# A change to a kernel

A Trainium2 kernel in raw Bass. Each change is traced through the code before it is run; then its result is given, and at the end why.

## The inputs

From the reference program:

~~~python
D_MODEL = 1024
BATCH = 1
SEQ = 256
DEPTH = 1
D_MIX = D_MODEL
D_POOL = D_MIX // 2
POOL_WINDOWS = (2, 4, 8, 16)
N_POOL_GROUPS = len(POOL_WINDOWS)
POOL_GROUP = D_POOL // N_POOL_GROUPS
D_ATTN = D_MIX - D_POOL
HEAD_DIM = 64
N_HEADS = D_ATTN // HEAD_DIM
DILATED_PATTERNS = ((128, 1), (512, 4), (2048, 16))
Q_BLOCK = 128
N_EXPERTS = 32
TOP_K = 4
D_EXPERT = D_MODEL
SWIGLU_LIMIT = 7.0
SWIGLU_ALPHA = 1.702
EPS = 1e-5
NEG_INF = -1e30
kernel_name = 'hybrid_pool_dilated_attn_moe'
_drawn_inputs = setup_inputs
def setup_inputs(seed: int = 0) -> dict:
    key = jax.random.key(seed)
    ks = jax.random.split(key, 14)
    f32 = jnp.float32
    d_in = D_POOL + 3 * D_ATTN
    nrm = lambda k, shape, scale: jax.random.normal(k, shape, f32) * scale
    return {
        'x': nrm(ks[0], (BATCH, SEQ, D_MODEL), 1.0),
        'g_mix': 1.0 + nrm(ks[1], (DEPTH, D_MODEL), 0.02),
        'w_in': nrm(ks[2], (DEPTH, D_MODEL, d_in), D_MODEL ** -0.5),
        'w_pool': nrm(ks[3], (DEPTH, N_POOL_GROUPS, POOL_GROUP, POOL_GROUP), POOL_GROUP ** -0.5),
        'pool_scale': 1.0 + nrm(ks[4], (DEPTH, D_POOL), 0.02),
        'w_out': nrm(ks[5], (DEPTH, D_MIX, D_MODEL), D_MIX ** -0.5),
        'g_ffn': 1.0 + nrm(ks[6], (DEPTH, D_MODEL), 0.02),
        'w_router': nrm(ks[7], (DEPTH, D_MODEL, N_EXPERTS), D_MODEL ** -0.5),
        'b_router': nrm(ks[8], (DEPTH, N_EXPERTS), 0.01),
        'w_gu': nrm(ks[9], (DEPTH, N_EXPERTS, D_MODEL, 2 * D_EXPERT), D_MODEL ** -0.5),
        'b_gu': nrm(ks[10], (DEPTH, N_EXPERTS, 2 * D_EXPERT), 0.01),
        'w_down': nrm(ks[11], (DEPTH, N_EXPERTS, D_EXPERT, D_MODEL), D_EXPERT ** -0.5),
        'b_down': nrm(ks[12], (DEPTH, N_EXPERTS, D_MODEL), 0.01),
        'g_final': 1.0 + nrm(ks[13], (D_MODEL,), 0.02),
    }
def setup_inputs(seed=0):
    import zlib
    import numpy as np
    out = dict(_drawn_inputs(seed))
    spreads = {}
    factors = {'b_gu': 8.0, 'b_down': 8.0, 'g_final': 2.745}
    for name, (base, spread) in spreads.items():
        noise = np.random.default_rng([zlib.crc32(name.encode()), seed]).standard_normal(out[name].shape)
        drawn = base * np.exp(spread * noise) if base else spread * noise
        out[name] = __import__('jax').numpy.asarray(drawn.astype(out[name].dtype))
    for name, factor in factors.items():
        out[name] = (out[name] * factor).astype(out[name].dtype)
    return out
~~~

## The kernel

This version passes the check below. Parts that the changes do not touch are left out, as marked.

~~~python
from contextlib import ExitStack
import concourse.bass as bass
import numpy as np
from concourse import mybir
F32 = mybir.dt.float32
F32R = mybir.dt.float32r
I32 = mybir.dt.int32
U32 = mybir.dt.uint32
ALU = mybir.AluOpType
ACT = mybir.ActivationFunctionType
AX = mybir.AxisListType
P = 128
T, D = 256, 1024
TT = T // P
DC = D // P
DP = 512
DA = 512
# ... lines 18 to 25 left out
N_IN = DP + 3 * DA
# ... lines 27 to 29 left out
GU_U, DN_U = 4, 2
# ... lines 31 to 37 left out
for _name, _w in (("ident", P), ("earlier", P), ("ones", P), ("slots", SLOTS), ("experts", E),
# ... lines 39 to 42 left out
def constants():
# ... lines 44 to 48 left out
    put("ident", np.eye(P))
# ... lines 50 to 62 left out
def hybrid_layer(nc, x, g_mix, w_in, w_pool, pool_scale, w_out, g_ffn, w_router, b_router,
                 w_gu, b_gu, w_down, b_down, g_final, consts, out):
    KB = 1024
    with ExitStack() as ctx:
# ... lines 67 to 71 left out
        def at(name, shape, dt, off):
            size = 4
            for s in shape[1:]:
                size *= s
            assert off + size <= arena_bytes, (name, off, size)
            return nc.alloc_sbuf_tensor_at(name, shape, dt, offset=base + off)
# ... lines 78 to 80 left out
        acc = at("acc", [P, TT, D], F32, 160 * KB)
# ... lines 82 to 94 left out
        h2 = at("h2", [P, TT, D], F32, 184 * KB)
        disp = at("disp", [P, TT, 2, SLOTS], F32, 192 * KB + 256)
        gated = at("gated", [P, TT, 2, 2, SLOTS], F32, 193 * KB + 256)
        gfin = at("gfin", [P, D], F32, 48 * KB)
        outs = at("outs", [P, TT, D], F32, 52 * KB)
        junk3 = [at(f"junk3{t}", [P, D], F32, (184 + 4 * t) * KB) for t in range(TT)]
# ... lines 101 to 113 stand in the diff
        diag = at("diag", [P, TT, P], F32, 184 * KB)
        vecs = at("vecs", [2 * DC + 4, P], F32, 196 * KB + 256)
        mixh = [at("mixh0", [P, DC // 2, T], F32R, 168 * KB), at("mixh1", [P, DC // 2, T], F32R, 176 * KB)]
        mixl = [at("mixl0", [P, DC // 2, T], F32R, 172 * KB), at("mixl1", [P, DC // 2, T], F32R, 180 * KB)]
        pooled = at("pooled", [P, 4, T], F32, 64 * KB)
        wpool = at("wpool", [P, 4, P], F32, 68 * KB)
# ... lines 120 to 129 left out
        junk2 = [at(f"junk2{t}", [P, D], F32, (192 * KB + 256, 188 * KB)[t]) for t in range(TT)]
# ... lines 131 to 133 left out
        top = [0]
        def small(name, shape, dt=F32):
# ... lines 136 to 138 left out
            top[0] += (size + 31) // 32 * 32
            return at(name, shape, dt, top[0] - (size + 31) // 32 * 32)
        top[0] = 197 * KB + 4 * TT * H * (HD + 1)
# ... lines 142 to 156 left out
        top[0] = 197 * KB
# ... lines 158 to 175 left out
        assert top[0] <= 197 * KB + 4 * TT * H * (HD + 1)
        ps = ctx.enter_context(nc.psum_tensor("ps", [P, 8, 512], F32))
        GU = (0, 2)
        Y = (4, 5)
        M = (6, 7)
        ATT = (6, 7, 4, 5)
        def c_(name, rows=P):
            lo, hi = _AT[name]
            return cst[0:rows, lo:hi]
# ... lines 185 to 187 left out
        half_used = sem("half_used")
# ... lines 189 to 195 left out
        down_loaded = [[sem(f"down_loaded{h}{u}") for u in range(DN_U)] for h in range(2)]
# ... lines 197 to 203 left out
        wout_high, wout_low, half_projected = sem("wout_high"), sem("wout_low"), sem("half_projected")
# ... lines 205 to 208 left out
        squares, inv_ready, rstd_ready, scaled = sem("squares"), sem("inv_ready"), sem("rstd_ready"), sem("scaled")
# ... lines 210 to 212 left out
        win_high, win_low, ymix_dve = (
            [sem(f"win_high{h}") for h in range(2)], [sem(f"win_low{h}") for h in range(2)], sem("ymix_dve"))
        diag_ready, rsb_turned, rsb_ready = sem("diag_ready"), sem("rsb_turned"), sem("rsb_ready")
        q_summed, u_summed, k_summed = sem("q_summed"), sem("u_summed"), sem("k_summed")
# ... lines 217 to 224 left out
        half_added, wrt_scaled = sem("half_added"), sem("wrt_scaled")
        projected, h2_turned, h2T_act, h2T_dve, logits = (
            sem("projected"), sem("h2_turned"), sem("h2T_act"), sem("h2T_dve"), sem("logits"))
# ... lines 228 to 237 left out
        first_disp, disp_ready, gated_ready, gathered, xT_ready = (
            sem("first_disp"), sem("disp_ready"), sem("gated_ready"), sem("gathered"), sem("xT_ready"))
        pair_copied, disp_turned, dispT_ready = sem("pair_copied"), sem("disp_turned"), sem("dispT_ready")
        scattered, added, pair_taken = sem("scattered"), sem("added"), sem("pair_taken")
# ... lines 242 to 257 left out
        def _(sp):
            sp.dma_start(cst[:, 0:P], consts[:, 0:P]).then_inc(ident_loaded, 16)
            def load_x(b):
                cols = slice(b * 2 * P, (b + 1) * 2 * P)
                sp.dma_start(acc[:, :, cols], x[0, :, cols].rearrange("(t p) n -> p t n", p=P)).then_inc(x_loaded[b], 16)
            load_x(0)
            sp.dma_start(win[0][0][:, 0:DA], w_in[0, 0:P, DP:DP + DA]).then_inc(q_loaded, 16)
            sp.dma_start(win[0][0][:, DA:HALF], w_in[0, 0:P, DP + DA:DP + 2 * DA]).then_inc(win_loaded[0][0], 16)
            for h in range(2):
                for c in range(1 - h, DC):
                    if h == 0:
                        sp.dma_start(win[0][c][:, :], w_in[0, c * P:(c + 1) * P, DP:DP + 2 * DA]).then_inc(
# ... lines 270 to 274 left out
                    if h == 0 and c < DC // 2:
                        load_x(c)
                    if h == 0 and c == 5:
                        sp.dma_start(cst[:, P:N_CONST], consts[:, P:N_CONST]).then_inc(const_loaded, 16)
            sp.dma_start(wrt[:], w_router[0].rearrange("(c p) e -> p c e", p=P)).then_inc(router_loaded, 16)
# ... lines 280 to 288 stand in the diff
                sp.dma_start(dst, src).then_inc(gu_loaded[half][u], 16)
            def load_gu_piece(e, k, s, loaded):
                src = w_gu[0, bass.ds(e, 1), 4 * (k // 2) * P:4 * (k // 2 + 1) * P, :].rearrange("a (p r) n -> p (a r) n", r=4)
                sp.dma_start(raw[:, s], src[:, 2 * (k % 2):2 * (k % 2) + 2, :]).then_inc(loaded[k], 16)
            def load_halves(e, s):
# ... lines 294 to 298 left out
            def load_down(e, u, s, loaded):
                src = w_down[0, bass.ds(e, 1), :, :].rearrange("a (p r) n -> p (a r) n", r=8)
                sp.dma_start(raw[:, s].rearrange("p b (r n) -> p (b r) n", r=2),
                             src[:, 4 * u:4 * u + 4, :]).then_inc(loaded[u], 16)
            def load_pieces(e, u, s):
                src = w_down[0, bass.ds(e, 1), :, :].rearrange("a (p r) n -> p (a r) n", r=8)
                for v in range(2):
                    sp.dma_start(raw[:, s, v, :].rearrange("p (r n) -> p r n", r=2),
# ... lines 307 to 319 stand in the diff
            load_gu_piece(1, 0, 4, second_loaded)
# ... lines 321 to 329 stand in the diff
            triples = sp.snap(sp.value_load(further[0:1, 0:1], min_val=0, max_val=MORE) + 4)
            def free(i, k):
                before = PRE_U + k - RAW
                sp.wait_ge(unit_used, i * ITER_U + (before if isinstance(i, int) and i == 0 and before < 4 else before + 1))
            def iteration(j, third, last=False, small=None, small_next=None):
# ... lines 335 to 350 left out
                def down(e, u, k, loaded):
                    free(i, k)
                    load_down(e, u, at_(k), loaded)
                k = GU_U
                if j is not None:
                    down(a, 1, k + 1, down_loaded[0])
# ... lines 357 to 364 left out
                else:
                    for u in range(DN_U):
                        down(a + 1, u, k + u, down_loaded[1])
                if not last:
                    gate_up(nxt + 1, ITER_U, 1, small_next)
                    down(nxt, 0, ITER_U + GU_U, down_loaded[0])
# ... lines 371 to 383 left out
            sp.dma_start(gfin[:], g_final.rearrange("(a n) -> a n", a=1).broadcast_to([P, D])).then_inc(gfin_loaded, 16)
# ... lines 385 to 391 left out
        def _(pool):
# ... lines 393 to 407 left out
            for g, w in enumerate(WINDOWS):
                ins = pool.tensor_tensor(pooled[:, g, 0:PAD], window_sums(g)[:, PAD:2 * PAD],
                                         c_("invcount")[:, g * PAD:(g + 1) * PAD], ALU.mult)
# ... lines 411 to 419 left out
        def _(act):
# ... lines 421 to 424 left out
            act.activation(scrap[:, 0:1], c_("ident")[:, 0:1], ACT.Sqrt)
            def win_part(h, c):
                act.wait_ge(win_loaded[h][c], 16)
                act.activation(winh[h][c][:, :], win[h][c][:, :], ACT.Copy).then_inc(win_high[h], 1)
            def turned_high(b):
                act.wait_ge(x_turned, b + 1)
                for c in (2 * b, 2 * b + 1):
                    ins = act.activation(hTh[:, c, :], ps[:, b, (c % 2) * T:(c % 2 + 1) * T], ACT.Copy,
# ... lines 433 to 437 left out
            act.activation(winh[0][0][:, 0:DA], win[0][0][:, 0:DA], ACT.Copy).then_inc(win_high[0], 1)
            act.wait_ge(win_loaded[0][0], 16)
            act.activation(winh[0][0][:, DA:HALF], win[0][0][:, DA:HALF], ACT.Copy).then_inc(win_high[0], 1)
# ... lines 441 to 450 left out
            for t in range(TT):
                act.activation(junk[t][:], acc[:, t, :], ACT.Square, accum_out=ssq[:, t:t + 1]).then_inc(squares, 1)
# ... lines 453 to 458 left out
            act.activation(scrap[:, 1:2], c_("ident")[:, 0:1], ACT.Exp)
            act.wait_ge(q_summed, 1)
            act.activation(qT[:].rearrange("p c t -> p (c t)"), ps[:, 6:8, :].rearrange("p a b -> p (a b)"),
                           ACT.Copy).then_inc(q_ready, 1)
            for c in range(6, DC):
                win_part(1, c)
# ... lines 465 to 471 stand in the diff
            def exps(tile, sm):
                act.wait_ge(max_ready, tile + 1)
                for s in range(H):
                    ins = act.activation(sm[:, s, :], sm[:, s, :], ACT.Exp, bias=nmx[:, tile, s:s + 1],
                                         accum_out=den[:, tile, s:s + 1])
# ... lines 477 to 479 left out
            def copy_probs(n):
                act.wait_ge(probs_turned, n + 1)
                act.activation(prT_of(n), turned_probs(n), ACT.Copy).then_inc(prT_act, 1)
            copy_probs(0)
            copy_probs(2)
# ... lines 485 to 487 left out
            act.activation(vau[:, 1], ps[:, 3, :].rearrange("p (h d) -> p h d", h=H), ACT.Copy,
                           scale=rs[:, 1:2]).then_inc(v_ready, 1)
            copy_probs(4)
            for j in range(4):
                act.wait_ge(attended, j + 1)
                act.activation(mixh[1][:, j, :], ps[:, ATT[j], 0:T],
                               ACT.Copy).then_inc(ymix_ready, 1)
            act.wait_ge(ypool_done, 1)
            for g in range(4):
                ins = act.activation(mixh[0][:, g, :], ps[:, 4 + g // 2, (g % 2) * T:(g % 2 + 1) * T], ACT.Copy,
                                     scale=vecT[:, DC + g:DC + g + 1])
                if g % 2:
                    ins.then_inc(ypool_high, 1)
            act.activation(scrap[:, 2:3], c_("ident")[:, 0:1], ACT.Sqrt)
            def root(t):
# ... lines 503 to 510 stand in the diff
                act.activation(h2T[:, c:c + n, t * P:(t + 1) * P], ps[:, bank, 0:n * P].rearrange("p (c t) -> p c t", c=n),
                               ACT.Copy).then_inc(h2T_act, 1)
# ... lines 513 to 526 stand in the diff
                act.activation(e4[:, t, :], v8[:, t, 0:K], ACT.Exp, bias=nv1[:, t:t + 1],
                               accum_out=s4[:, t:t + 1]).then_inc(exp4_done, 1)
            act.activation(scrap[:, 4:5], c_("ident")[:, 0:1], ACT.Sigmoid)
            def gu_copy(e, half, used):
                act.wait_ge(unit_used, used)
                if not (isinstance(e, int) and e == 0):
                    act.wait_ge(gu_turned, e)
                act.activation(gu[:].rearrange("p (r q) -> p r q", r=8),
                               ps[:, GU[half]:GU[half] + 2, :].rearrange("p a b -> p (a b)").rearrange(
                                   "p (q r) -> p r q", r=8), ACT.Copy).then_inc(gu_copied, 1)
# ... lines 537 to 539 left out
            def y_copy(i, half, used):
# ... lines 541 to 543 left out
                act.activation(ysc[:, half, :], ps[:, Y[half], :], ACT.Copy).then_inc(outputs_ready, 1)
# ... lines 545 to 551 left out
            def iteration(i, last):
# ... lines 553 to 559 left out
                else:
                    act.activation(scrap[:, 5:6], c_("ones")[:, 0:1], ACT.Sqrt)
                    act.wait_ge(unit_used, used(i, ITER_U - GU_U))
                    act.activation(ysc[0:SLOTS, 1, :], ps[0:SLOTS, Y[1], :], ACT.Copy).then_inc(outputs_ready, 1)
# ... lines 564 to 567 left out
            for t in range(TT):
                act.wait_ge(added, last_pair * 4 + 2 + TT + 2 * t)
                act.activation(junk3[t][:], acc[:, t, :], ACT.Square, accum_out=ssq[:, t:t + 1]).then_inc(squares, 1)
# ... lines 571 to 575 left out
            act.activation(outs[:, 0, 0:512], outs[:, 0, 0:512], ACT.Copy, scale=rs[:, 0:1]).then_inc(out_ready[0], 1)
        @block.vector
        def _(dve):
# ... lines 579 to 586 left out
            def win_rest(h, c):
                dve.wait_ge(win_high[h], c + 2 - h)
                dve.tensor_tensor(winl[h][c][:, :], win[h][c][:, :], winh[h][c][:, :].bitcast(F32),
                                  ALU.subtract).then_inc(win_low[h], 1)
# ... lines 591 to 598 left out
            for n, cols in enumerate((slice(0, DA), slice(DA, HALF))):
                dve.wait_ge(win_high[0], n + 1)
                dve.tensor_tensor(winl[0][0][:, cols], win[0][0][:, cols], winh[0][0][:, cols].bitcast(F32),
                                  ALU.subtract).then_inc(win_low[0], 1)
# ... lines 603 to 610 left out
            dve.wait_ge(squares, 2)
            link(dve.tensor_scalar(inv[:], ssq[:], 1.0 / D, EPS, ALU.mult, ALU.add))
# ... lines 613 to 617 left out
            for t in range(TT):
                ins = dve.tensor_scalar(diag[:, t, :], c_("ident"), rs[:, t:t + 1], None, ALU.mult)
# ... lines 620 to 626 left out
                return dve.tensor_tensor(out_, ps[:, bank:bank + 2, :].rearrange("p a (b t) -> p (a b) t", b=2),
                                         bc(rsb[:].rearrange("p (a t) -> p a t", a=1), P, 4, T), ALU.mult)
            dve.wait_ge(rsb_ready, 1)
            dve.wait_ge(k_summed, 1)
            by_rstd(kT[:], 4).then_inc(k_ready, 1)
            for c in range(5, DC):
# ... lines 633 to 639 stand in the diff
                dve.scalar_tensor_tensor(
                    out=sm[:], in0=ps[:, bank:bank + H * keys // 512, :].rearrange("p a (b k) -> p (a b) k", k=keys),
                    scalar=rsq[:, 1 - n:2 - n], in1=bc(c_(lncount).rearrange("p (a k) -> p a k", a=1), P, H, keys),
                    op0=ALU.mult, op1=ALU.add).then_inc(masked, 1)
                dve.wait_ge(masked, n + 1)
# ... lines 645 to 652 left out
            def copy_probs(n):
                dve.wait_ge(probs_turned, n + 1)
                dve.tensor_copy(prT_of(n), turned_probs(n)).then_inc(prT_dve, 1)
            mask_and_max(0, sm1, 4, "lncount1", 2 * P)
            mask_and_max(1, sm0, 4, "lncount0", P)
            wout_rest(4)
            wout_rest(5)
# ... lines 660 to 671 stand in the diff
            copy_probs(5)
            for j in range(4):
                dve.wait_ge(ymix_ready, j + 1)
                dve.tensor_tensor(mixl[1][:, j, :], ps[:, ATT[j], 0:T],
                                  mixh[1][:, j, :].bitcast(F32), ALU.subtract).then_inc(ymix_dve, 1)
            dve.wait_ge(windows_summed, 1)
            for g, w in enumerate(WINDOWS):
# ... lines 679 to 686 stand in the diff
                    out=mixl[0][:, g, :], in0=ps[:, 4 + g // 2, (g % 2) * T:(g % 2 + 1) * T],
                    scalar=vecT[:, DC + g:DC + g + 1],
                    in1=mixh[0][:, g, :].bitcast(F32), op0=ALU.mult, op1=ALU.subtract)
            ins.then_inc(ypool_ready, 1)
            def add_mixer(t, lo, hi, count):
                dve.wait_ge(projected, count)
                return dve.tensor_tensor(acc[:, t, lo * 512:hi * 512],
                                         ps[:, 2 * t + lo:2 * t + hi, :].rearrange("p a b -> p (a b)"),
                                         acc[:, t, lo * 512:hi * 512], ALU.add)
            def copy_turned(count, t, c, n, bank):
                dve.wait_ge(h2_turned, count)
                dve.tensor_copy(h2T[:, c:c + n, t * P:(t + 1) * P],
                                ps[:, bank, 0:n * P].rearrange("p (c t) -> p c t", c=n)).then_inc(h2T_dve, 1)
            def inverse_tile(t, count):
                dve.wait_ge(squares, count + 1)
                link(dve.tensor_scalar(inv[:, t:t + 1], ssq[:, t:t + 1], 1.0 / D, EPS, ALU.mult, ALU.add))
                dve.reciprocal(inv[:, t:t + 1], inv[:, t:t + 1]).then_inc(inv_ready, 1)
            def top(t):
                dve.wait_ge(logits, t + 1)
                dve.wait_ge(rstd_ready, t + 2)
                link(dve.scalar_tensor_tensor(out=lg[:, t, :], in0=ps[:, t, 0:E], scalar=rs[:, t:t + 1],
                                              in1=brt[:], op0=ALU.mult, op1=ALU.add))
                link(dve.max(v8[:, t, :], lg[:, t, :]))
                link(dve.max_index(i8[:, t, :], v8[:, t, :], lg[:, t, :]))
                link(dve.tensor_tensor(onehot[:, t], bc(c_("experts").rearrange("p (a e) -> p a e", a=1), P, K, E),
                                       bc(i8[:, t, 0:K].rearrange("p (k a) -> p k a", a=1), P, K, E), ALU.is_equal))
                dve.tensor_reduce(mask[:, t, :], onehot[:, t].rearrange("p k e -> p e k"), AX.X,
                                  ALU.add).then_inc(mask_ready, 1)
            def first_slots(t, counts):
# ... lines 716 to 719 left out
                return dve.tensor_tensor(disp[:, t, :, :],
                                         bc(c_("slots").rearrange("p (a s) -> p a s", a=1), P, 2, SLOTS),
                                         bc(rank[:, t, 0:2].rearrange("p (a b) -> p a b", b=1), P, 2, SLOTS), ALU.is_equal)
            def gather_copy(job, count):
                dve.wait_ge(gathered, count)
                dve.tensor_tensor(xT[:, 4 * job:4 * job + 4].rearrange("p c e s -> p c (e s)"),
                                  ps[:, M[job], :].rearrange("p (c s) -> p c s", c=4),
                                  bc(gT[:, 4 * job:4 * job + 4].rearrange("p (c a) -> p c a", a=1), P, 4, P),
                                  ALU.mult).then_inc(xT_ready, 1)
            dve.wait_ge(router_loaded, 32)
            dve.wait_ge(gT_loaded, 16)
            for c in range(DC):
# ... lines 732 to 748 stand in the diff
            top(1)
            dve.tensor_scalar(nv1[:], v8[:, :, 0], -1.0, None, ALU.mult).then_inc(top_ready, 1)
            first_slots(1, ps[:, 3, 0:E]).then_inc(disp_ready, 1)
            dve.wait_ge(exp4_done, 2)
            link(dve.reciprocal(r4[:], s4[:]))
# ... lines 754 to 758 left out
            link(dve.scalar_tensor_tensor(out=over[:], in0=c_("limits"), scalar=most[:, 0:1], in1=c_("triples"),
# ... lines 760 to 773 left out
            def build_gated(count):
                dve.wait_ge(pair_copied, count)
                for t in range(TT):
                    for a in range(2):
                        ins = dve.tensor_scalar(gated[:, t, a, :, :],
                                                bc(c_("slots").rearrange("p (a s) -> p a s", a=1), P, 2, SLOTS),
                                                rpair[:, t, a:a + 1], cpair[:, t, a:a + 1], ALU.is_equal, ALU.mult)
                ins.then_inc(gated_ready, 1)
            def build_disp(e):
                for t in range(TT):
                    mine = rank[:, t, bass.ds(e, 2)].rearrange("p (a b) -> p a b", b=1)
                    ins = dve.tensor_tensor(disp[:, t, :, :],
                                            bc(c_("slots").rearrange("p (a s) -> p a s", a=1), P, 2, SLOTS),
# ... lines 787 to 806 left out
            turned = ps[:, M[0]:M[0] + 2, :].rearrange("p a (m s) -> p (a m) s", s=SLOTS)
# ... lines 808 to 820 left out
            def add_scattered(i, job):
                dve.wait_ge(scattered, i * 4 - 4 + (job + 1))
                part = acc[:, job // 2, (job % 2) * 512:(job % 2 + 1) * 512]
                dve.tensor_tensor(part, ps[:, M[job % 2], :], part, ALU.add).then_inc(added, 1)
            dve.wait_ge(biasT_ready, 4)
            clip(0, 0)
            def iteration(i, last):
                swiglu(i * 2, 0)
                if not isinstance(i, int):
                    for job in range(4):
                        add_scattered(i, job)
                dve.wait_ge(disp_turned, i + 1)
                dve.tensor_copy(dispT[:].rearrange("p a t q -> p (a t q)"), ps[:, M[0], :]).then_inc(dispT_ready, 1)
# ... lines 834 to 854 left out
            for job in range(4):
                dve.wait_ge(scattered, last_pair * 4 + (job + 1))
                part = acc[:, job // 2, (job % 2) * 512:(job % 2 + 1) * 512]
                dve.tensor_tensor(part, ps[:, job, :], part, ALU.add).then_inc(added, 1)
            def weigh(t, h):
                cols = slice(h * 512, (h + 1) * 512)
                return dve.scalar_tensor_tensor(out=outs[:, t, cols], in0=acc[:, t, cols], scalar=rs[:, t:t + 1],
                                                in1=gfin[:, cols], op0=ALU.mult, op1=ALU.mult)
            inverse_tile(0, 2 * TT + 1)
            dve.wait_ge(gfin_loaded, 16)
            dve.wait_ge(added, last_pair * 4 + 4 + TT)
            dve.tensor_tensor(outs[:, 0, 0:512], acc[:, 0, 0:512], gfin[:, 0:512], ALU.mult).then_inc(out_weighted, 1)
# ... lines 867 to 873 left out
        def _(pe):
            def mm(out_, lhsT, rhs, start=True, stop=True, shared=False):
                return pe.matmul(out_, lhsT, rhs, start=start, stop=stop, skip_group_check=shared)
            pe.wait_ge(ident_loaded, 16)
            def turn_x(b):
                pe.wait_ge(x_loaded[b], 16)
                for c in (2 * b, 2 * b + 1):
                    for t in range(TT):
                        ins = pe.transpose(ps[:, b, (c % 2) * T + t * P:(c % 2) * T + (t + 1) * P],
                                           acc[:, t, c * P:(c + 1) * P], c_("ident"))
                ins.then_inc(x_turned, 1)
            for _ in range(3):
                mm(ps[:, 4, 0:P], c_("ident"), c_("ident"))
            turn_x(0)
            pe.wait_ge(vec_loaded, 48)
            pe.transpose(ps[:, 7, 0:2 * DC + 4], vecs[:], c_("ident", 2 * DC + 4)[:, 0:2 * DC + 4]).then_inc(vec_turned, 1)
            def by_channel(c, bank, h, column):
                last = c == DC - 1
                for j in range(4):
                    o = ps[:, bank + j // 2, (j % 2) * T:(j % 2 + 1) * T]
                    cols = slice(column + j * P, column + (j + 1) * P)
                    first = c == 0
                    mm(o, winh[h][c][:, cols], hTh[:, c, :], start=first and j % 2 == 0, stop=False, shared=True)
                    mm(o, winh[h][c][:, cols], hTl[:, c, :], start=False, stop=False, shared=True)
                    ins = mm(o, winl[h][c][:, cols], hTh[:, c, :], start=False, stop=last, shared=True)
                return ins
            def first_chunk(parts):
                for product, (w, x_) in enumerate(((winh, hTh), (winh, hTl), (winl, hTh))):
                    if product == 1:
                        pe.wait_ge(hTl_ready, 1)
                    for n, (bank, column) in enumerate(parts):
                        if product != 1:
                            pe.wait_ge((win_low if product else win_high)[0], n + 1)
                        for j in range(4):
                            mm(ps[:, bank + j // 2, (j % 2) * T:(j % 2 + 1) * T],
                               w[0][0][:, column + j * P:column + (j + 1) * P], x_[:, 0, :],
                               start=product == 0 and j % 2 == 0, stop=False, shared=True)
            def by_token(c, h, column):
                first, last = c == 0, c == DC - 1
                for t in range(TT):
                    o, cols, tok = ps[:, 2 + t, :], slice(column, column + DA), slice(t * P, (t + 1) * P)
                    mm(o, hTh[:, c, tok], winh[h][c][:, cols], start=first, stop=False)
                    mm(o, hTh[:, c, tok], winl[h][c][:, cols], start=False, stop=False)
                    ins = mm(o, hTl[:, c, tok], winh[h][c][:, cols], start=False, stop=last)
                return ins
            for _ in range(5):
                mm(ps[:, 5, 0:P], c_("ident"), c_("ident"))
# ... lines 921 to 924 left out
            for c in range(1, DC):
# ... lines 926 to 928 left out
                pe.wait_ge(win_low[0], c + 2)
                q = by_channel(c, 6, 0, 0)
                k = by_channel(c, 4, 0, DA)
                if c == 6:
                    pe.wait_ge(const_loaded, 16)
                    pe.wait_ge(diag_ready, 1)
                    for t in range(TT):
                        ins = mm(ps[:, 2, t * P:(t + 1) * P], c_("ones"), diag[:, t, :])
# ... lines 937 to 939 left out
            def score(n, bank, keys):
                tile = 1 - n
                for h in range(H):
# ... lines 943 to 945 left out
                    ins = mm(ps[:, bank + s // per, (s % per) * keys:(s % per + 1) * keys],
# ... lines 947 to 949 left out
            for c in range(4):
                pe.wait_ge(win_low[1], c + 1)
                by_channel(c, 0, 1, 0)
                v = by_token(c, 1, DP)
# ... lines 954 to 957 left out
                if c == 1:
                    pe.wait_ge(masked, 1)
                    score(1, 4, P)
            v.then_inc(half_used, 1)
            def project(t, n, chunks):
# ... lines 963 to 986 stand in the diff
            pe.wait_ge(prT_act, 1)
            turn_probs(4)
            pe.wait_ge(prT_dve, 1)
            turn_probs(5)
            def attend(j, kb):
                for a in range(2):
                    rows, s = slice(a * HD, (a + 1) * HD), 4 * a + j
                    ins = mm(ps[rows, ATT[j], kb * P:T], vau[:, kb, 2 * j + a, :],
# ... lines 995 to 1004 left out
            for j in range(2):
                attend(j, 0).then_inc(attended, 1)
            for j in range(2, 4):
                attend(j, 1)
                attend(j, 0).then_inc(attended, 1)
# ... lines 1010 to 1016 stand in the diff
                    for g in range(4):
                        ins = mm(ps[:, 4 + g // 2, (g % 2) * T:(g % 2 + 1) * T], wpool[:, g, :], pooled[:, g, :])
                    ins.then_inc(ypool_done, 1)
                pe.wait_ge(wout_low, c - 3)
                for t in range(TT):
                    for n in range(2):
# ... lines 1023 to 1032 stand in the diff
                return ins
            def route(t, chunks):
# ... lines 1035 to 1085 stand in the diff
                        ins = mm(ps[:, M[job], (c % 4) * P:(c % 4 + 1) * P],
                                 h2[:, t, c * P:(c + 1) * P],
                                 disp[:, t, :, :], start=t == 0, stop=t == TT - 1)
                ins.then_inc(gathered, 1)
            def gu_unit(half, c, s, count, pieces=None):
                r = c % 2
# ... lines 1092 to 1098 left out
                for b in range(2):
                    for h in range(2):
                        col = h * FE + b * 512
                        weights = early[:, r, col:col + 512] if s is None else raw[:, s, r, col:col + 512]
                        ins = mm(ps[h * SLOTS:(h + 1) * SLOTS, GU[half] + b, :], xT[:, c, half, :],
# ... lines 1104 to 1107 left out
            def down_unit(half, u, s, count, last=False):
                if not last:
                    pe.wait_ge(down_loaded[half][u], count * 16)
                for r in range(4):
# ... lines 1112 to 1114 left out
                    for h in range(2):
                        col = r % 2 * D + h * 512
                        ins = mm(ps[h * SLOTS:(h + 1) * SLOTS, Y[half], :], actT[:, half, m, :],
                                 raw[:, s, r // 2, col:col + 512], start=m == 0, stop=m == DC - 1)
                ins.then_inc(unit_used, 1)
            def turn_gu(e):
                pe.wait_ge(gu_copied, e + 1)
                for m in range(DC):
                    ins = pe.transpose(ps[:, M[m // 4], (m % 4) * P:(m % 4 + 1) * P],
                                       gu[:, m * P:(m + 1) * P], c_("ident"))
                ins.then_inc(gu_turned, 1)
            def scatter(t, biases):
                for h in range(2):
                    rows = slice(h * SLOTS, (h + 1) * SLOTS)
                    if biases:
                        mm(ps[:, M[h], :], combT[rows, t, :], bdown[rows, :], stop=False)
                    for a in range(2):
                        ins = mm(ps[:, M[h], :], dispT[rows, a, t, :], ysc[rows, a, :],
# ... lines 1133 to 1144 left out
            for t in range(TT):
                ins = pe.transpose(ps[:, 4, t * P:(t + 1) * P], comb2[:, t, :], c_("ident"))
# ... lines 1147 to 1151 left out
            def iteration(j, third, last, first=False, biases=False, pieces=None):
                i = number(j, third)
                for k in range(DC):
# ... lines 1155 to 1165 left out
                    if k == 2 and not first:
                        pe.wait_ge(added, i * 4 - 4 + (TT + 2))
                        scatter(1, biases)
                    if k == 3:
                        if not first:
                            pe.wait_ge(added, i * 4 - 4 + (TT + 3))
                        pe.wait_ge(gated_ready, i + 1)
                        for a in range(2):
                            for t in range(TT):
                                ins = pe.transpose(ps[:, M[0], (2 * a + t) * P:(2 * a + t + 1) * P],
                                                   gated[:, t, a, :, :].rearrange("p c s -> p (c s)"), c_("ident"))
# ... lines 1177 to 1179 left out
                if not last:
# ... lines 1181 to 1183 left out
                    if not first:
                        pe.wait_ge(added, i * 4 - 4 + (TT + 4))
# ... lines 1186 to 1189 left out
                else:
                    pe.wait_ge(dispT_ready, i + 1)
                    pe.wait_ge(added, i * 4 - 4 + (TT + 4))
# ... lines 1193 to 1211 left out
            def last_scatter(a, t):
                for h in range(2):
                    rows = slice(h * SLOTS, (h + 1) * SLOTS)
                    ins = mm(ps[:, 2 * t + h, :], dispT[rows, a, t, :], ysc[rows, a, :], start=a == 0, stop=a == 1)
# ... lines 1216 to 1230 left out
_INS = ["x", "g_mix", "w_in", "w_pool", "pool_scale", "w_out", "g_ffn", "w_router", "b_router",
        "w_gu", "b_gu", "w_down", "b_down", "g_final"]
def kernel(**inputs):
# ... lines 1234 to 1241 left out
    args.append(nc.dram_tensor("out", (1, T, D), F32, kind="ExternalOutput").ap())
# ... lines 1243 to 1245 left out
~~~

## The check

Each version is built for the chip and then run in the instruction-level simulator with its race detector on. The run must end, and the outputs must be finite and agree with the reference within bounds. A version can fail by a data race, a semaphore race, a deadlock, NaN or inf, wrong values, a read of memory that it has not written, or a refusal by the build. The simulator fills memory that was never written with NaN and refuses most reads of bytes that still belong to an earlier tile.

## Change 1, to the kernel above

~~~diff
--- before.py
+++ after.py
@@ -101,13 +101,15 @@
         def win_at(h, c, high):
             if h == 0:
                 return (64 + 32 * high + 4 * c) * KB
-            return (((16, 32), (0, 48))[c // 4][high] + 4 * (c % 4)) * KB
+            return ((16 + 16 * high + 4 * c) if c < 4 else ((0, 48)[c // 6] + 8 * high + 4 * (c % 2))) * KB
         win = [[at(f"win{h}{c}", [P, HALF], F32, win_at(h, c, 0)) for c in range(DC)] for h in range(2)]
         winl = [[at(f"winl{h}{c}", [P, HALF], F32R, win_at(h, c, 0)) for c in range(DC)] for h in range(2)]
         winh = [[at(f"winh{h}{c}", [P, HALF], F32R, win_at(h, c, 1)) for c in range(DC)] for h in range(2)]
-        wout = at("wout", [P, DC, D], F32, 128 * KB)
-        woutl = at("woutl", [P, DC, D], F32R, 128 * KB)
-        wouth = at("wouth", [P, DC, D], F32R, 96 * KB)
+        WOUT_HIGH, WOUT_LOW = (128, 96, 112, 120), (136, 104, 144, 152)
+        wout2 = [at(f"wout2{b}", [P, 2, D], F32, WOUT_LOW[b] * KB) for b in range(DC // 2)]
+        wout = [at(f"wout{c}", [P, D], F32, (WOUT_LOW[c // 2] + 4 * (c % 2)) * KB) for c in range(DC)]
+        woutl = [at(f"woutl{c}", [P, D], F32R, (WOUT_LOW[c // 2] + 4 * (c % 2)) * KB) for c in range(DC)]
+        wouth = [at(f"wouth{c}", [P, D], F32R, (WOUT_HIGH[c // 2] + 4 * (c % 2)) * KB) for c in range(DC)]
         hTh = at("hTh", [P, DC, T], F32R, 168 * KB)
         hTl = at("hTl", [P, DC, T], F32R, 176 * KB)
         junk = [at(f"junk{t}", [P, D], F32, (188 + 4 * t) * KB + 256) for t in range(TT)]
@@ -280,9 +282,11 @@
             sp.dma_start(brt[:], b_router.broadcast_to([P, E])).then_inc(router_loaded, 16)
             sp.dma_start(gT[:].rearrange("p (k r) -> p k r", r=4),
                          g_ffn.rearrange("a (k p r) -> p (a k) r", p=P, r=4)).then_inc(gT_loaded, 16)
-            for b in (2, 3, 0, 1):
-                sp.dma_start(wout[:, 2 * b:2 * b + 2, :], w_out[0, 2 * b * P:2 * (b + 1) * P, :].rearrange(
+            def load_wout(b):
+                sp.dma_start(wout2[b][:], w_out[0, 2 * b * P:2 * (b + 1) * P, :].rearrange(
                     "(c p) n -> p c n", p=P)).then_inc(wout_loaded[b], 16)
+            for b in (2, 3, 0):
+                load_wout(b)
             def load_gu(e, u, s, half):
                 dst = raw[:, s:s + 2].rearrange("p b r n -> p (b r n)")
                 src = w_gu[0, bass.ds(e, 1), 4 * u * P:4 * (u + 1) * P, :].rearrange("a (p r) n -> p (a r n)", r=4)
@@ -307,13 +311,15 @@
                                  src[:, 4 * u + 2 * v:4 * u + 2 * v + 2, :]).then_inc((halves_loaded, piece_loaded)[u][v], 16)
             sp.wait_ge(q_summed, 1)
             sp.wait_ge(k_summed, 1)
+            load_wout(1)
             sp.dma_start(wpool[:], w_pool[0].rearrange("g c d -> c g d")).then_inc(wpool_loaded, 16)
             sp.wait_ge(half_used, 1)
             load_gu(0, 0, 1, 0)
+            sp.wait_ge(half_used, 2)
+            load_down(0, 1, 0, down_loaded[0])
             sp.wait_ge(win_used, 1)
             first_rows = w_gu[0, 0:1, 4 * P:8 * P, :].rearrange("a (p r) n -> p (a r) n", r=4)
             sp.dma_start(raw[:, 3], first_rows[:, 0:2, :]).then_inc(gu_loaded[0][1], 16)
-            load_down(0, 1, 0, down_loaded[0])
             sp.wait_ge(attended, 4)
             load_gu_piece(1, 1, 5, second_loaded)
             sp.wait_ge(ypool_done, 1)
@@ -321,9 +327,10 @@
             sp.wait_ge(half_projected, 1)
             sp.dma_start(early[:], first_rows[:, 2:4, :]).then_inc(early_loaded, 16)
             load_gu_piece(1, 3, 7, second_loaded)
+            sp.wait_ge(half_projected, 2)
+            load_down(0, 0, 8, down_loaded[0])
             sp.wait_ge(projected, 3)
             load_gu_piece(1, 2, 6, second_loaded)
-            load_down(0, 0, 8, down_loaded[0])
             sp.wait_ge(logits, 2)
             sp.dma_start(bgu[:], b_gu[0]).then_inc(bgu_loaded, 16)
             sp.wait_ge(rounds_ready, 1)
@@ -465,7 +472,7 @@
             def wout_part(c):
                 if c % 2 == 0:
                     act.wait_ge(wout_loaded[c // 2], 16)
-                act.activation(wouth[:, c, :], wout[:, c, :], ACT.Copy).then_inc(wout_high, 1)
+                act.activation(wouth[c][:, :], wout[c][:, :], ACT.Copy).then_inc(wout_high, 1)
             act.wait_ge(k_summed, 1)
             for c in (4, 5, 6, 7, 0):
                 wout_part(c)
@@ -503,8 +510,9 @@
                 act.wait_ge(inv_ready, t + 2)
                 act.activation(rs[:, t:t + 1], inv[:, t:t + 1], ACT.Sqrt).then_inc(rstd_ready, 1)
                 act.wait_ge(rstd_ready, t + 2)
-                act.activation(h2[:, t, :].rearrange("p (u r q) -> p u q r", u=2, r=4),
-                               acc[:, t, :].rearrange("p (u q r) -> p u q r", u=2, r=4), ACT.Copy,
+            def scale_half(t, u):
+                act.activation(h2[:, t, u * 512:(u + 1) * 512].rearrange("p (r q) -> p q r", r=4),
+                               acc[:, t, u * 512:(u + 1) * 512].rearrange("p (q r) -> p q r", r=4), ACT.Copy,
                                scale=rs[:, t:t + 1]).then_inc(scaled, 1)
             def copy_turned(count, t, c, n, bank):
                 act.wait_ge(h2_turned, count)
@@ -513,14 +521,20 @@
             act.wait_ge(added, 1)
             act.activation(junk2[0][:], acc[:, 0, :], ACT.Square, accum_out=ssq[:, 0:1]).then_inc(squares, 1)
             copy_turned(1, 0, 0, 4, 4)
-            root(0)
             act.wait_ge(half_added, 1)
             act.activation(junk2[1][:, 0:512], acc[:, 1, 0:512], ACT.Square, accum_out=ssqh[:, 0:1]).then_inc(squares, 1)
-            copy_turned(3, 1, 0, 4, 6)
+            root(0)
+            act.wait_ge(squares, 3)
+            scale_half(0, 0)
             act.wait_ge(added, 2)
             act.activation(junk2[1][:, 512:D], acc[:, 1, 512:D], ACT.Square, accum_out=ssqh[:, 1:2]).then_inc(squares, 1)
+            copy_turned(3, 1, 0, 4, 6)
             copy_turned(4, 1, 4, 2, 7)
+            scale_half(0, 1)
             root(1)
+            act.wait_ge(squares, 5)
+            scale_half(1, 0)
+            scale_half(1, 1)
             act.activation(scrap[:, 3:4], c_("ones")[:, 0:1], ACT.Exp)
             act.wait_ge(top_ready, 1)
             for t in range(TT):
@@ -633,7 +647,7 @@
                 win_rest(1, c)
             def wout_rest(c):
                 dve.wait_ge(wout_high, (c + 4) % DC + 1)
-                dve.tensor_tensor(woutl[:, c, :], wout[:, c, :], wouth[:, c, :].bitcast(F32),
+                dve.tensor_tensor(woutl[c][:, :], wout[c][:, :], wouth[c][:, :].bitcast(F32),
                                   ALU.subtract).then_inc(wout_low, 1)
             def mask_and_max(n, sm, bank, lncount, keys):
                 dve.wait_ge(scores, n + 1)
@@ -660,12 +674,11 @@
             normalise(0, sm1, 2 * P)
             wout_rest(6)
             normalise(1, sm0, P)
+            copy_probs(1)
+            copy_probs(3)
+            wout_rest(7)
             dve.wait_ge(u_summed, 1)
             by_rstd(uT[:, :, PAD:W], 0).then_inc(u_ready, 1)
-            copy_probs(1)
-            copy_probs(3)
-            for c in (7, 0, 1):
-                wout_rest(c)
             dve.wait_ge(win_used, 1)
             dve.tensor_scalar(vau[:, 0], ps[:, 2, :].rearrange("p (h d) -> p h d", h=H), rs[:, 0:1], None,
                               ALU.mult).then_inc(v_ready, 1)
@@ -679,8 +692,8 @@
                 ins = dve.scalar_tensor_tensor(out=pooled[:, g, PAD:T], in0=window_sums(g)[:, 2 * PAD:W], scalar=1.0 / w,
                                                in1=uT[:, g, 2 * PAD:W], op0=ALU.mult, op1=ALU.subtract)
             ins.then_inc(means_ready, 1)
-            wout_rest(2)
-            wout_rest(3)
+            for c in range(4):
+                wout_rest(c)
             for g in range(4):
                 dve.wait_ge(ypool_high, g // 2 + 1)
                 ins = dve.scalar_tensor_tensor(
@@ -732,17 +745,17 @@
                 ins = dve.tensor_scalar(wrt[:, c, :], wrt[:, c, :], vecT[:, DC + 4 + c:DC + 5 + c], None, ALU.mult)
             ins.then_inc(wrt_scaled, 1)
             add_mixer(0, 0, 2, 1).then_inc(added, 1)
+            add_mixer(1, 0, 1, 2).then_inc(half_added, 1)
             copy_turned(2, 0, 4, 4, 5)
             inverse_tile(0, 2)
-            add_mixer(1, 0, 1, 2).then_inc(half_added, 1)
-            top(0)
             dve.wait_ge(projected, 3)
             for q in range(2):
                 cols = slice(512 + q * 256, 768 + q * 256)
                 dve.tensor_tensor(acc[:, 1, cols], ps[:, 3, q * 256:(q + 1) * 256], acc[:, 1, cols], ALU.add).then_inc(
                     added if q else half_added, 1)
+            top(0)
+            copy_turned(4, 1, 6, 2, 4)
             first_slots(0, ps[:, 5, 0:E]).then_inc(first_disp, 1)
-            copy_turned(4, 1, 6, 2, 4)
             dve.wait_ge(squares, 5)
             link(dve.tensor_tensor(ssq[:, 1:2], ssqh[:, 0:1], ssqh[:, 1:2], ALU.add))
             inverse_tile(1, 4)
@@ -963,24 +976,29 @@
                 tok, cols, o = slice(t * P, (t + 1) * P), slice(n * 512, (n + 1) * 512), ps[:, 2 * t + n, :]
                 for c in chunks:
                     high, low = mixh[c // 4][:, c % 4, tok], mixl[c // 4][:, c % 4, tok]
-                    mm(o, high, wouth[:, c, cols], start=c == 4, stop=False)
-                    mm(o, high, woutl[:, c, cols], start=False, stop=False)
-                    ins = mm(o, low, wouth[:, c, cols], start=False, stop=c == 3)
+                    mm(o, high, wouth[c][:, cols], start=c == 4, stop=False)
+                    mm(o, high, woutl[c][:, cols], start=False, stop=False)
+                    ins = mm(o, low, wouth[c][:, cols], start=False, stop=c == 3)
                 return ins
             def turn_probs(n):
                 for j in range(4):
                     src = sm0[:, 4 * (n - 4) + j, :] if n >= 4 else sm1[:, 2 * n + j // 2, (j % 2) * P:(j % 2 + 1) * P]
                     ins = pe.transpose(ps[:, 4 + n % 4, j * P:(j + 1) * P], src, c_("ident"))
                 ins.then_inc(probs_turned, 1)
-            for c in range(4, DC):
+            for c in range(4, 6):
                 pe.wait_ge(win_low[1], c + 1)
-                u = by_channel(c, 0, 1, 0)
-            u.then_inc(u_summed, 1)
+                by_channel(c, 0, 1, 0)
+                v = by_token(c, 1, DP)
+            v.then_inc(half_used, 1)
             pe.wait_ge(normalised, 1)
             pe.wait_ge(masked, 2)
             for n in range(4):
                 turn_probs(n)
-            for c in range(4, DC):
+            for c in range(6, DC):
+                pe.wait_ge(win_low[1], c + 1)
+                u = by_channel(c, 0, 1, 0)
+            u.then_inc(u_summed, 1)
+            for c in range(6, DC):
                 v = by_token(c, 1, DP)
             v.then_inc(win_used, 1)
             pe.wait_ge(normalised, 2)
@@ -1010,7 +1028,8 @@
             pe.wait_ge(u_ready, 1)
             for c in range(4, DC):
                 pe.wait_ge(ymix_dve, c - 3)
-                if c == DC - 1:
+                if c == 6:
+                    pe.wait_ge(ymix_dve, 4)
                     pe.wait_ge(pooled_ready, 1)
                     pe.wait_ge(means_ready, 1)
                     pe.wait_ge(wpool_loaded, 16)
@@ -1023,10 +1042,15 @@
                         ins = project(t, n, (c,))
             ins.then_inc(half_projected, 1)
             pe.wait_ge(ypool_ready, 1)
+            pe.wait_ge(wout_low, 6)
+            for t in range(TT):
+                for n in range(2):
+                    ins = project(t, n, range(2))
+            ins.then_inc(half_projected, 1)
             pe.wait_ge(wout_low, DC)
-            project(0, 0, range(4))
-            project(0, 1, range(4)).then_inc(projected, 1)
-            project(1, 0, range(4)).then_inc(projected, 1)
+            project(0, 0, range(2, 4))
+            project(0, 1, range(2, 4)).then_inc(projected, 1)
+            project(1, 0, range(2, 4)).then_inc(projected, 1)
             def turn_chunks(t, chunks, bank):
                 for n, c in enumerate(chunks):
                     ins = pe.transpose(ps[:, bank, n * P:(n + 1) * P], acc[:, t, c * P:(c + 1) * P], c_("ident"))
@@ -1035,51 +1059,49 @@
                 for c in chunks:
                     ins = mm(ps[:, t, 0:E], h2T[:, c, t * P:(t + 1) * P], wrt[:, c, :], start=c == 0, stop=c == DC - 1)
                 return ins
-            def first_gather(t, job):
-                for c in range(4 * job, 4 * job + 4):
-                    ins = mm(ps[:, M[job], (c % 4) * P:(c % 4 + 1) * P],
+            def first_gather(t, chunks):
+                for c in chunks:
+                    ins = mm(ps[:, M[c // 4], (c % 4) * P:(c % 4 + 1) * P],
                              h2[:, t, c * P:(c + 1) * P],
                              disp[:, t, :, :], start=t == 0 and c % 4 == 0, stop=t == TT - 1, shared=True)
                 return ins
             pe.wait_ge(added, 1)
             turn_chunks(0, range(4), 4).then_inc(h2_turned, 1)
             turn_chunks(0, range(4, DC), 5).then_inc(h2_turned, 1)
-            project(1, 1, range(2))
+            project(1, 1, range(2, 4)).then_inc(projected, 1)
             pe.wait_ge(wrt_scaled, 1)
             pe.wait_ge(h2T_act, 1)
             pe.wait_ge(h2T_dve, 1)
             route(0, range(DC)).then_inc(logits, 1)
             pe.wait_ge(half_added, 1)
             turn_chunks(1, range(4), 6).then_inc(h2_turned, 1)
-            project(1, 1, range(2, 4)).then_inc(projected, 1)
+            pe.wait_ge(half_added, 2)
+            turn_chunks(1, (4, 5), 7)
+            pe.wait_ge(added, 2)
+            turn_chunks(1, (6, 7), 4).then_inc(h2_turned, 1)
             pe.wait_ge(mask_ready, 1)
             mm(ps[:, 5, 0:E], c_("earlier"), mask[:, 0, :]).then_inc(ranked, 1)
             pe.wait_ge(h2T_act, 2)
             route(1, range(4))
-            for _ in range(3):
-                mm(ps[:, 2, 0:P], c_("ident"), c_("ident"))
-            pe.wait_ge(half_added, 2)
-            turn_chunks(1, (4, 5), 7)
-            pe.wait_ge(added, 2)
-            turn_chunks(1, (6, 7), 4).then_inc(h2_turned, 1)
-            for _ in range(4):
-                mm(ps[:, 2, 0:P], c_("ident"), c_("ident"))
             pe.wait_ge(h2T_act, 3)
             pe.wait_ge(h2T_dve, 2)
             route(1, range(4, DC)).then_inc(logits, 1)
             mm(ps[:, 3, 0:E], c_("ones"), mask[:, 0, :], stop=False, shared=True)
             pe.wait_ge(first_disp, 1)
             pe.wait_ge(scaled, 1)
-            first_gather(0, 0)
-            first_gather(0, 1)
+            first_gather(0, range(4))
+            pe.wait_ge(scaled, 2)
+            first_gather(0, range(4, 6))
             pe.wait_ge(mask_ready, 2)
             mm(ps[:, 3, 0:E], c_("earlier"), mask[:, 1, :], start=False, shared=True).then_inc(ranked, 1)
+            first_gather(0, range(6, DC))
             mm(ps[:, 5, 0:E], c_("ones"), mask[:, 0, :], stop=False)
             mm(ps[:, 5, 0:E], c_("ones"), mask[:, 1, :], start=False).then_inc(ranked, 1)
             pe.wait_ge(disp_ready, 1)
-            pe.wait_ge(scaled, 2)
-            first_gather(1, 0).then_inc(gathered, 1)
-            first_gather(1, 1).then_inc(gathered, 1)
+            pe.wait_ge(scaled, 3)
+            first_gather(1, range(4)).then_inc(gathered, 1)
+            pe.wait_ge(scaled, 4)
+            first_gather(1, range(4, DC)).then_inc(gathered, 1)
             def gather(job):
                 for c in range(4 * job, 4 * job + 4):
                     for t in range(TT):
~~~

### Trace

1. The diff, hunk by hunk.
 - `win_at`: h=1 chunks 4 to 7 move. `wout`, `woutl` and `wouth` become per-chunk tensors, plus `wout2`.
 - SP: `load_wout(b)` for 2, 3, 0 early and for 1 after `k_summed`; `load_down(0, 1, 0)` after `half_used` 2; `load_down(0, 0, 8)` after `half_projected` 2.
 - ACT: `wout_part` indexing; `scale_half` split out of `root`, so `scaled` reaches 4; copies reordered.
 - DVE: `wout_rest` order, `by_rstd(uT)` later, `top(0)` after the second-half adds.
 - PE: u/v chunks split 4,5 / 6,7; pool product at c=6; extra projection stage; dummy matmuls dropped; `first_gather` by chunks.

2. Addresses of win, h=1. Each chunk is 4 KB. Chunks 0..3 stay low at 16..32, high at 32..48. For c=4,5, `c // 6` is 0: low 0 and 4, high 8 and 12. For c=6,7: low 48 and 52, high 56 and 60. No pair overlaps. A raw slot is 2*2048*4 = 16 KB, so slot 0 holds exactly chunks 4,5, slots 1 and 2 hold chunks 0..3, and slot 3 holds 6,7. DMA now writes 48..56 early; among printed tensors only `gfin` and `outs` lie there, both late. Lines 82 to 94 and 120 to 129 are left out.

3. Does the earlier `load_down(0, 1, 0)` overwrite live weights? PE runs `for c in range(4, 6)` with `by_channel` and `by_token`, then `v.then_inc(half_used, 1)`, the second increment. Matmuls complete in program order, so both readers are finished. DVE and ACT accesses precede `win_low[1] >= c + 1`, which PE waited for. Slot 0 has no other chunk. Slot 3 still waits for `win_used`, after chunks 6,7. Both closed.

4. Addresses of wout. Low: b0 136..144, b1 104..112, b2 144..152, b3 152..160. High: b0 128..136, b1 96..104, b2 112..120, b3 120..128. These are eight disjoint 8 KB ranges. `wout2[b]` and `wout[2b]`, `wout[2b+1]` name the same bytes, so the DMA writes what ACT reads. The DMA shape [P, 2, D] matches the source rearrangement.

5. Low b1 lies on `winh[0][2]` and `winh[0][3]` (104..112). `load_wout(1)` stands behind `sp.wait_ge(q_summed, 1)` and `sp.wait_ge(k_summed, 1)`, which end the h=0 matmuls. DVE's reads of those bytes precede `win_low[0]`, waited for by PE. High b1, b2 and b3 are written by ACT after its `k_summed` wait. Low b0, b2, b3 and high b0 lie in 128..160, where the old kernel already loaded wout unguarded, and no printed tensor is live there. The load of b1 depends on PE's sums only, so ACT's wait on `wout_loaded[1]` cannot close a cycle.

6. Raw loads over wout. Slot 7 (112..128) is high b2,b3, and `half_projected` 1 follows chunks 4..7. `early` is loaded at the same point; its address is left out, but the bytes freed then (112..128 and 144..160) are the same as in the old layout: there too chunks 4..7 had high 112..128 and low 144..160. Slot 8 (128..144) is high and low b0. PE runs `project(t, n, range(2))` for all four banks before the second `half_projected`. Slot 6 (96..112) is b1, and `projected` 3 comes from `project(1, 1, range(2, 4))`. Every load follows its last reader.

7. Order of `woutl`. DVE: 4,5,6,7, then 0,1,2,3. `wout_low >= c - 3` gives 1 for chunk 4 and 4 for chunk 7; `>= 6` covers chunks 0 and 1; `>= DC` covers all. `wout_rest(c)` waits `(c + 4) % DC + 1`: 4→1, 7→4, 0→5, 3→8, matching ACT's printed start (4,5,6,7,0). The placement of ACT's parts 1..3 is left out; they need only b0 and b1 loads.

8. Accumulation in project. Start at c==4, then 5,6,7, then 0,1, then 2,3 with stop at c==3. Each of banks 0..3 receives each chunk once: 0/0, 0/1, 1/0 after `wout_low` 8, and 1/1 after the first turns. Nothing else writes bank 3 between. Closed.

9. PE middle section. `turn_probs(0..3)` writes banks 4..7 while u and v groups are open in 0..3: different banks. It still follows `masked` 2 and `normalised` 1. DVE copies 1 and 3 need `probs_turned`, then `wout_rest(7)`, then `u_summed`. PE's u for chunks 6,7 needs only `win_low[1]`, issued earlier on DVE. No cycle. `u_ready` still precedes projection into banks 0,1.

10. Pool product at c=6. It writes banks 4,5, held by attention results j=2,3. The old c=7 wait gave 4; c - 3 is now only 3, and the new `pe.wait_ge(ymix_dve, 4)` supplies the missing one. `means_ready` on DVE is preceded by chunks 4..7 of `wout_rest` and the ymix loop, among others, and nothing there needs `ypool_done`. Then DVE does 0..3 and waits `ypool_high`, which ACT can give after `ypool_done`. Closed.

11. Tail ordering across engines. DVE: add tile 0 (`added` 1), add half of tile 1 (`half_added` 1), copy bank 5, inverse, wait `projected` 3, quarters (`half_added` 2, `added` 2), `top(0)`. PE reaches `projected` 3 after turns needing `added` 1 only. ACT: square, copy bank 4, square half, `root(0)` needing `inv_ready` 2, from DVE after `squares` 3. PE's `logits` 1 needs both copies. `top(0)` gives `mask_ready` 1, for which PE waits after it has turned chunks into 6, 7, 4. DVE then copies bank 4 and waits for the rank product. No wait points backwards.

12. PSUM in the tail. Bank 4 is rewritten after `h2T_act` 1. Bank 6 is read by ACT (`h2T_act` 2), bank 7 by ACT (3), bank 4 by DVE (`h2T_dve` 2); all are waited before `first_gather`. Bank 5's `ones` products follow `first_disp`, so DVE has read it. Bank 3 is written after `added` 2; VectorE is strict FIFO by the Trainium skill's tensor-engine page, so both quarter reads are over.

13. `scale_half`. With u=0, h2 columns 0..511 take (r q) from acc's (q r), the same permutation as before; u=1 likewise. Counts: (0,0)=1, (0,1)=2, (1,0)=3, (1,1)=4. PE waits 1 for chunks 0..3, 2 for 4..7, 3 and 4 for tile 1. Could `junk2[1]` (188..192) destroy h2 tile 1? Both squares are issued first and `act.wait_ge(squares, 5)` precedes the scaling. Tile 0 is at 184..188, clear of it. `junk2[0]` overlaps `disp`, but `disp` follows `inv_ready`, hence `squares` 3.

14. Deadlock on `scaled`: PE waits 2 before `mask_ready` 2. ACT's `scale_half(0, 1)` precedes `root(1)` and needs only `h2_turned` 4. `top(1)` then needs `rstd_ready` 3 and `logits` 2, both reachable.

15. `first_gather` flags: tile 0 starts at c=0 in bank 6 and c=4 in bank 7; chunks 5, 6, 7 find cleared bits and overwrite; tile 1 adds. The bank 3 and bank 5 products between them touch other banks. `gathered` 1 covers bank 6, 2 covers bank 7.

16. Weighing: no fault found. The riskiest new access is the load of wout b1 over `winh[0]`, closed by `sp.wait_ge(k_summed, 1)`; next is the pool product at c=6, closed by `pe.wait_ge(ymix_dve, 4)`. Remaining doubt lies in unprinted allocations near 48..56 KB. The forecast is a pass.

Verdict before the run: it passes the check (chance of passing: 88 in 100).

### Result

The version read memory that it had not written, or went out of bounds.

~~~text
RuntimeError: Attempt to read data for sbuf tensor wout4_128 (id: 86) accessed memory that's potentially conflicting with
  - wout22_122 (line 77, 
~~~

## Trying a fix

The message, cut off after "(line 77,", refuses a read through `wout4_128` (id: 86, the reader's) because the bytes conflict with `wout22_122`. `load_wout(2)` writes `wout2[2][:]`, the allocation `wout22`, 8 KB at 144 KB. `wout[4]` is a separate allocation at 144 KB. After `wout_loaded[2]` reaches 16, ACT's `wout_part(4)` reads `wout[4]`, which nothing wrote: to the simulator those bytes belong to `wout22`. The changed line `wout = [at(...)]`, beside `wout2`, set this off. Step 4 counted equal addresses as enough. All eight `wout` chunks share the slip, in `wout_part` and in `wout_rest`. A repair must make writer and readers use one allocation. Deriving each `wout[c]` as a slice of `wout2[c // 2]` mends all of them at the definition and keeps every address, DMA and count.

~~~diff
--- before.py
+++ after.py
@@ -108,5 +108,5 @@
         WOUT_HIGH, WOUT_LOW = (128, 96, 112, 120), (136, 104, 144, 152)
         wout2 = [at(f"wout2{b}", [P, 2, D], F32, WOUT_LOW[b] * KB) for b in range(DC // 2)]
-        wout = [at(f"wout{c}", [P, D], F32, (WOUT_LOW[c // 2] + 4 * (c % 2)) * KB) for c in range(DC)]
+        wout = [wout2[c // 2][:, c % 2, :] for c in range(DC)]
         woutl = [at(f"woutl{c}", [P, D], F32R, (WOUT_LOW[c // 2] + 4 * (c % 2)) * KB) for c in range(DC)]
         wouth = [at(f"wouth{c}", [P, D], F32R, (WOUT_HIGH[c // 2] + 4 * (c % 2)) * KB) for c in range(DC)]
~~~

The loads and both kinds of reader now name the same allocation, and `[:, :]` on a two-dimensional slice leaves it unchanged. `woutl` still replaces one 4 KB half while the other half of `wout2` may be unread; the old kernel likewise wrote `woutl` chunks over its `wout` and read other chunks later. No address or semaphore count changes. The remaining risk is a later ordering fault that this early refusal hid; a pass is the likelier outcome. Chance of passing: 84 in 100.

The patched version passed the check.

The run confirms that reading `wout[c]` as a slice of `wout2[c // 2]` satisfies the check. The patched version was not run on a chip. Bytes, DMAs, waits and counts are those of the failing version, so the patch quiets the ownership check while the program does the same work as before. It gives up no overlap and no part of the change. The one definition covers `wout_part` and `wout_rest`, so no other place is left to mend.

## Why change 1 failed

The rule that decides the case is the check's: most reads of bytes that still belong to an earlier tile are refused, the one in `wout_part` among them, and a tensor declared separately counts as another owner even where address and dtype agree. Before the change one tensor, `wout`, was both the DMA's destination and the source of ACT and DVE, so the rule held.

A chip would likely be unharmed: `act.wait_ge(wout_loaded[c // 2], 16)` stands before the read, and the Trainium skill's DMA page says all data has landed at the full 16.

The trace in hindsight. Step 4 went wrong. It says "`wout2[b]` and `wout[2b]`, `wout[2b+1]` name the same bytes, so the DMA writes what ACT reads." It did not ask under which name the bytes were written. The printed code showed it: `at(...)` makes a separate tensor for each call, `load_wout` writes only `wout2[b]`, and nothing printed writes `wout[c]`.

The closing step looked to unprinted allocations near 48 to 56 KB, which the message does not concern. With the names joined, the patched version passed with those allocations unchanged.

To carry over. Where a change gives one SBUF range two tensor names, check that each read uses the name under which the bytes were last written; equal address, size and dtype do not satisfy this checker.
